# A change to a kernel

A Trainium2 kernel in Tile. Each change is traced through the code before it is run; then its result is given, and at the end why.

## The inputs

From the reference program:

~~~python
D_MODEL = 1024
BATCH = 1
SEQ = 1024
DEPTH = 1
DEC_BATCH = 8
DEC_SEQ = 8
PAST_LEN = 8192
PAGE_SIZE = 128
D_FF = 2816
POOL_WINDOWS = (2, 4, 8, 16)
N_POOL_GROUPS = 4
POOL_WIDTH = D_MODEL
POOL_GROUP = POOL_WIDTH // N_POOL_GROUPS
POOL_HIST = 16 - 1
SSD_EXPAND = 2
D_INNER = SSD_EXPAND * D_MODEL
SSD_HEAD_DIM = 64
N_SSD_HEADS = D_INNER // SSD_HEAD_DIM
N_SSD_GROUPS = 4
HEADS_PER_GROUP = N_SSD_HEADS // N_SSD_GROUPS
D_STATE = 128
CONV_WIDTH = 4
BC_DIM = N_SSD_GROUPS * D_STATE
CONV_DIM = D_INNER + 2 * BC_DIM
CHUNK = 128
N_BRANCHES = 2
IN_PROJ_DIM = POOL_WIDTH + D_INNER + CONV_DIM + N_SSD_HEADS + N_BRANCHES * D_MODEL
EPS = 1e-6
kernel_name = 'hybrid_pool_ssd_macaron_step'
~~~

The reference program's inputs, by name, type and shape:

~~~text
x_prompt: float32 [1, 1024, 1024]
x_sample: float32 [8, 8, 1024]
state_pool: float32 [1, 8, 15, 1024]
state_conv: float32 [1, 8, 3, 3072]
state_ssm: float32 [1, 8, 32, 64, 128]
norm_ffn1: float32 [1, 1024]
ffn1_w_in: float32 [1, 1024, 5632]
ffn1_w_out: float32 [1, 2816, 1024]
norm_mix: float32 [1, 1024]
w_in: float32 [1, 1024, 8224]
pool_w_group: float32 [1, 4, 256, 256]
pool_scale: float32 [1, 1024]
pool_w_out: float32 [1, 1024, 1024]
conv_w: float32 [1, 4, 3072]
conv_b: float32 [1, 3072]
dt_bias: float32 [1, 32]
a_log: float32 [1, 32]
d_skip: float32 [1, 32]
ssd_norm: float32 [1, 2048]
ssd_w_out: float32 [1, 2048, 1024]
w_o: float32 [1, 1024, 1024]
norm_ffn2: float32 [1, 1024]
ffn2_w_in: float32 [1, 1024, 5632]
ffn2_w_out: float32 [1, 2816, 1024]
norm_final: float32 [1024]
~~~

## The kernel

This version passes the check below. Parts that the changes do not touch are left out, as marked.

~~~python
from contextlib import ExitStack
import concourse.bass as bass
import concourse.tile as tile
from concourse import mybir
from concourse.masks import make_identity
from concourse._compat import with_exitstack
F32 = mybir.dt.float32
F32R = mybir.dt.float32r
I32 = mybir.dt.int32
AF = mybir.ActivationFunctionType
ALU = mybir.AluOpType
P = 128
D = 1024
KD = D // P
FF = 2816
NFF = FF // P
SEQ = 1024
NB, NT = 8, 8
NS = NB * NT
EPS = 1e-6
HIST = 15
CH = 128
NH, NG, HPG, HD, DS = 32, 4, 8, 64, 128
CONVD = 3072
OFF_U, OFF_Z, OFF_X, OFF_B, OFF_C = 0, 1024, 3072, 5120, 5632
OFF_DT, OFF_G0, OFF_G1 = 6144, 6176, 7200
HALVES = (0, 1)
NTOK = (512, 576)
PIECES = (((0, 512),), ((0, 288), (288, 576)), ((0, 256),), ((256, 576),))
HALF_OF = (0, 1, 1, 1)
NPAIR = (256, 288)
N_ACT, N_PAIR, N_BIG, N_PD = 42, 8, 3, 4
N_RAW, N_W = 6, 3
N_FX, N_S, N_PDF = 17, 4, 6
N_PLAIN, N_APART = (3, 2), 1
N_GATE = (6, 4)
PRODUCTS = (("1", 0), ("2", 1), ("6", 0), ("5", 2), ("7", 0), ("3", 2), ("4", 0))
STEP = (5.0, 3.8)
STEP_S = 1.0
POST, RIPE = 1.0, 3.0
GP = (1.5, 1.2)
HN_AT, HN_PACE = 25.0, 2.0
MP = 2.0
R_WAIT0 = 3.5
R_WAIT = 0.5
F_Y = 0.5
X1_AT = 4.0
T_AT, T_PACE = 2.0, 1.5
TURN_AT, CONST_AT = 60.0, 40.0
HP, HP_ST, HP_EV = 40, 0, 60
SETS = (((0,), (1,), (2,), (3,)), ((0, 1), (2,), (3,)))
PART_AT, PART_W, PART_PACE = 20.0, 4.0, 3.0
# ... lines 53 to 62 left out
):
    nc = tc.nc
    V, S, T, G = nc.vector, nc.scalar, nc.tensor, nc.gpsimd
    dma = nc.sync.dma_start
    cp = ctx.enter_context(tc.tile_pool(name="const", bufs=1))
    sp = ctx.enter_context(tc.tile_pool(name="work", bufs=2))
    dp = ctx.enter_context(tc.tile_pool(name="dram", bufs=1, space=bass.MemoryType.DRAM))
    uid = [0]
    def nm(s):
        uid[0] += 1
        return f"{s}_{uid[0]}"
    def act(shape=(P, 576), dt=F32, name="a"):
        return sp.tile(list(shape), dt, tag="act", bufs=N_ACT, name=nm(name))
    def pair(n, name="hl"):
        t = sp.tile([P, 2, 576], F32R, tag="pair", bufs=N_PAIR, name=nm(name))
        return t[:, 0, :n], t[:, 1, :n], t
    stage = {}
    def open_stage(name, npd):
        st = ExitStack()
        stage["p"] = st.enter_context(tc.tile_pool(name=name, bufs=2))
        stage["ps"] = st.enter_context(tc.tile_pool(name=name + "_psum", bufs=8, space=bass.MemoryType.PSUM))
        stage["npd"], stage["name"] = npd, name
        return st
    def big(dt=F32, name="b"):
        return stage["p"].tile([P, 4, 576], dt, tag="big", bufs=N_BIG, name=nm(name))
    def small(shape, name="s", bufs=2, dt=F32, pool=None):
        return (pool or stage["p"]).tile(list(shape), dt, tag=name, bufs=bufs, name=nm(name))
    def fx(dt=F32, name="x"):
        if stage["name"] == "mix":
            return act((P, 576), dt, name)
        return stage["p"].tile([P, 592], dt, tag="fx", bufs=N_FX, name=nm(name))
    def psum(tag="ps", name="ps"):
        npd = stage["npd"]
        return stage["ps"].tile([P, 512], F32, tag=tag, bufs=npd if tag == "pd" else 8 - npd, name=nm(name))
    pe = [0.0]
    chains = []
    class Chain:
        def __init__(self, gen, delay):
            self.gen, self.due, self.done = gen, pe[0] + delay, False
        def step(self):
            try:
                self.due = pe[0] + (next(self.gen) or 0.0)
            except StopIteration:
                self.done = True
                chains.remove(self)
    def start(gen, delay=0.0):
        c = Chain(gen, delay)
        chains.append(c)
        return c
    def later(delay, fn):
        def g():
            fn()
            return
            yield
        return start(g(), delay)
    def hold_back(d):
        for c in chains:
            c.due += d
    def finish(c):
        while not c.done:
            c.step()
    def tick():
        while chains:
            c = min(chains, key=lambda q: q.due)
            if c.due > pe[0]:
                return
            c.step()
    def mm(out, lhsT, rhs, start=True, stop=True, free=False):
        T.matmul(out, lhsT, rhs, start=start, stop=stop, skip_group_check=free)
        pe[0] += max(out.free_size(), 64) / 2400.0 * (1 if rhs.dtype == F32R else 4)
    def tr(out, in_, idn):
        T.transpose(out, in_, idn)
        pe[0] += 0.107
    def const(shape, src, name):
        t = cp.tile(list(shape), F32, tag=name, name=name)
        nc.scalar.dma_start(t, src)
        return t
    ident = cp.tile([P, P], F32, tag="ident", name="ident")
    make_identity(nc, ident)
    ones = cp.tile([P, P], F32, tag="ones", name="ones")
    G.memset(ones, 1.0)
    mhalf = cp.tile([P, 8], F32, tag="mhalf", name="mhalf")
    G.memset(mhalf, -0.5)
    rows = []
    def row_vec(src1d, n):
        rows.append((src1d, n))
        return sum(r[1] for r in rows[:-1])
# ... lines 150 to 160 left out
    cols = cp.tile([P, nr], F32, tag="cols", name="cols")
    def load_cols(lo_, hi_):
        rt = act((P, P), name="rows")
        at = 0
        for src, n in rows:
            if lo_ <= at < hi_:
                (dma if lo_ else nc.scalar.dma_start)(rt[at - lo_ : at - lo_ + n, :], src.rearrange("(k p) -> k p", p=P))
            at += n
        yield 8
        pt = psum("ps", "prow")
        tr(pt[:, : hi_ - lo_], rt[: hi_ - lo_, :], ident[: hi_ - lo_, : hi_ - lo_])
        V.tensor_copy(cols[:, lo_:hi_], pt[:, : hi_ - lo_])
    tri = cp.tile([P, P], F32, tag="tri", name="tri")
    strict = cp.tile([P, P], F32, tag="strict", name="strict")
    tri_s = cp.tile([NS, NS], F32, tag="tri_s", name="tri_s")
    strict_s = cp.tile([NS, NS], F32, tag="strict_s", name="strict_s")
    bsel = cp.tile([NS, NB], F32, tag="bsel", name="bsel")
    bsel3 = cp.tile([96, 4], F32, tag="bsel3", name="bsel3")
    invcnt = cp.tile([P, 16], F32, tag="invcnt", name="invcnt")
    dtb = cp.tile([NH, 1], F32, tag="dtb", name="dtb")
    Abc = cp.tile([P, NH], F32, tag="Abc", name="Abc")
    Dcol = cp.tile([P, 16], F32, tag="Dcol", name="Dcol")
    hp = [0]
    late = []
    def load_consts():
# ... lines 186 to 193 left out
        for hh in range(2):
# ... lines 195 to 199 left out
        yield 12
        S.activation(Abc, Abc, AF.Exp)
        V.tensor_scalar_mul(Abc, Abc, -1.0)
    xspill = [[dp.tile([P, NTOK[h]], F32, tag=f"xs{h}_{m}", name=f"xspill{h}_{m}") for m in range(KD)] for h in HALVES]
    accd = [[dp.tile([P, NTOK[h]], F32, tag=f"ac{h}_{m}", name=f"accd{h}_{m}") for m in range(KD)] for h in HALVES]
    acs_d = [dp.tile([4, NH, CH], F32, tag=f"acsd{h}", name=f"acsd{h}") for h in HALVES]
    acs_sd = dp.tile([NH, NS], F32, tag="acssd", name="acssd")
    cd_sd = dp.tile([NH, NB], F32, tag="cdsd", name="cdsd")
    dtd_sd = dp.tile([NS, NH], F32, tag="dtdsd", name="dtdsd")
    def spill(name, n):
        return [[dp.tile([P, NTOK[h]], F32, tag=f"{name}{h}_{k}", name=f"{name}{h}_{k}") for k in range(n)] for h in HALVES]
    convd, zd, gd, dhd, dld = (spill(*a) for a in (("cv", 24), ("zd", 16), ("gd", 16), ("dh", KD), ("dl", KD)))
    xnd = [dp.tile([P, NTOK[0]], F32, tag=f"xn{k}", name=f"xnd{k}") for k in range(KD)]
    dtp = [dp.tile([P, 576], F32, tag=f"dtp{h}", name=f"dtp{h}") for h in HALVES]
    ahead = {}
    def hold(t, src):
        G.tensor_copy(t[:1, :1], src)
    def load_w(w, k0, nk, c0, ncol=P, behind=None, keep=False):
        if (k0, c0) in ahead:
            return ahead.pop((k0, c0))
        if (w.tensor.name, k0, c0) in parted:
            nth[0] += 1
            out = []
            for t, src in zip(("wh", "wl"), parted[w.tensor.name, k0, c0]):
                if nth[0] % 2:
                    o = sp.tile([P, 4 * P], F32, tag="wraw", bufs=N_RAW, name=nm(t)).bitcast(F32R)
                else:
                    o = sp.tile([P, 4 * P], F32R, tag=t, bufs=N_W, name=nm(t))
# ... lines 228 to 231 left out
        raw, wh, wl = (sp.tile([P, 4 * P], d, tag=t, bufs=n, name=nm(t))[:, : nk * ncol]
# ... lines 233 to 240 left out
        if keep:
            to = [dp.tile([P, nk * P], F32, tag=nm("part"), name=nm("part")) for _ in range(2)]
# ... lines 243 to 247 left out
    def part(w, chunks, wait=PART_W, pace=PART_PACE):
        for k0, nk, c0 in chunks:
            t = fx(name="pr")[:, : nk * P]
            dma(t.rearrange("p (k c) -> p k c", c=P),
                w[k0 * P : (k0 + nk) * P, c0 : c0 + P].rearrange("(k p) c -> p k c", p=P))
            yield wait
            a = fx(F32R, "ph")[:, : nk * P]
            split(t, a, t.bitcast(F32R))
            to = [dp.tile([P, nk * P], F32, tag=nm("part"), name=nm("part")) for _ in range(2)]
# ... lines 257 to 260 left out
    def products(out, Wh, Wl, kk, cs, xs, k, nk):
        for ps_, (W, lo_) in enumerate(((Wh, False), (Wh, True), (Wl, False))):
            for (h, fh, fl), pts in zip(xs, out):
                X = (fl if lo_ else fh)[k]
                for pt, (a, b) in zip(pts, PIECES[h]):
                    mm(pt[:, : b - a], W[:, kk, cs], X[:, a:b],
                       start=(k == 0 and ps_ == 0), stop=(k == nk - 1 and ps_ == 2))
    def banks(xs, tag, name):
        return [[psum(tag, name) for _ in PIECES[x[0]]] for x in xs]
    def dense(w, rk0, nk, c0, xs, tag="pd", name="pd", keep=False):
        out = banks(xs, tag, name)
        for kb in range(0, nk, 4):
            n4 = min(4, nk - kb)
            wh, wl = load_w(w, rk0 + kb, n4, c0, keep=keep and xs[0][0] == 0)
            for kk in range(n4):
                products(out, wh, wl, kk, slice(0, P), xs, kb + kk, nk)
                tick()
        return out
    def dense2(w, rk0, c0, xs, tags=("pd", "pd"), name="pd"):
        wh, wl = load_w(w, rk0, 2, c0, 2 * P)
        for j in range(2):
            out = banks(xs, tags[j], name)
            for k in range(2):
                products(out, wh, wl, k, slice(j * P, (j + 1) * P), xs, k, 2)
            yield out
            tick()
    def split(src, hi, lo, scale=1.0):
        S.activation(hi, src, AF.Identity, scale=scale)
        if isinstance(scale, float) and scale == 1.0:
            V.tensor_tensor(lo, src, hi.bitcast(F32), op=ALU.subtract)
        else:
            V.scalar_tensor_tensor(lo, src, scale, hi.bitcast(F32), op0=ALU.mult, op1=ALU.subtract)
    def rsqrt(r, ss):
        G.tensor_tensor(r, ss, mhalf[: ss.shape[0], : ss.shape[1]], op=ALU.pow)
    def along(out, r, i, n=P):
        tr(out, r[:n, i : i + 1].broadcast_to([n, P]), ident[:n, :n])
    def rstd(tiles, h, count, out, pace=1.0):
        N = NTOK[h]
        nch = 4 + h
        s = act((P, N), name="ssq")
        for i, x in enumerate(tiles):
            if i == 0:
                S.activation(s, x, AF.Square)
            else:
                q = act((P, N), name="sq")
                S.activation(q, x, AF.Square)
                V.tensor_tensor(s, s, q, op=ALU.add)
            if i % 2:
                yield pace
        yield 2.0 * max(pace, 0.75)
        pt = psum("ps", "pss")
        for c in range(nch):
            n = P if c < 4 else NS
            mm(pt[:n, c : c + 1], s[:, c * P : c * P + n], ones[:, 0:1])
        sm = small((P, 3, 5), "rsm", 2, pool=sp)
        v = sm[:, 2, :nch]
        if h == 1:
            G.memset(sm[:, 2, 4:5], 1.0)
        V.tensor_scalar(sm[:, 2, :4], pt[:, :4], 1.0 / count, EPS, op0=ALU.mult, op1=ALU.add)
        if h == 1:
            V.tensor_scalar(sm[:NS, 2, 4:5], pt[:NS, 4:5], 1.0 / count, EPS, op0=ALU.mult, op1=ALU.add)
        rsqrt(sm[:, 0, :nch], v)
        yield R_WAIT0
        r = act((P, N), name="r")
        pr = psum("ps", "prb")
        for c in range(4):
            along(pr[:, c * P : (c + 1) * P], sm[:, 0], c)
        S.copy(r[:, :512], pr)
        if h == 1:
            along(pt[:, 64:128], sm[:, 0], 4, NS)
            S.copy(r[:, 512:], pt[:, 64:128])
        yield R_WAIT
        out.append(r)
        yield 1.5
    def scaled(out, pts, h, r):
        for pt, (a, b) in zip(pts, PIECES[h]):
            V.tensor_tensor(out[:, a:b], pt[:, : b - a], r[:, a:b], op=ALU.mult)
    def func(out, pts, h, f, scale=1.0):
        for pt, (a, b) in zip(pts, PIECES[h]):
            S.activation(out[:, a:b], pt[:, : b - a], f, scale=scale)
    def wino_weights(w, ka, kb, nk, ca, cb, raws=None):
# ... lines 342 to 344 left out
        def add(a, b, op, name):
            t = stage["p"].tile([P, 4 * P], F32, tag="wsum", bufs=N_S, name=nm(name))[:, : nk * P]
            with tc.high_priority(hp[0]):
                G.tensor_tensor(t, a, b, op=op)
            return t
        def parts(a):
            wh, wl = (sp.tile([P, 4 * P], F32R, tag=t, bufs=N_W, name=nm(t))[:, : nk * P] for t in ("wh", "wl"))
            with tc.high_priority(hp[0]):
                S.activation(wh, a, AF.Copy)
                V.tensor_tensor(wl, a, wh.bitcast(F32), op=ALU.subtract)
            return wh.rearrange("p (k c) -> p k c", c=P), wl.rearrange("p (k c) -> p k c", c=P)
# ... lines 356 to 366 left out
    def wino_raw(w, ka, kb, nk, ca, cb):
        out = []
        for k0, c0 in ((ka, ca), (kb, ca), (ka, cb), (kb, cb)):
            raw = sp.tile([P, 4 * P], F32, tag="wraw", bufs=N_RAW, name=nm("wraw"))[:, : nk * P]
            dma(raw.rearrange("p (k c) -> p k c", c=P), w[k0 * P : (k0 + nk) * P, c0 : c0 + P].rearrange("(k p) c -> p k c", p=P))
            out.append(raw)
        return out
    def wino(weights, nk, xs, after):
        banks = [[None] * 3 for _ in xs]
        for (p, b), (wh, wl) in zip(PRODUCTS, weights):
            for i, (h, X) in enumerate(xs):
# ... lines 378 to 396 left out
                tick()
    def combine(h, xn, hi, lo, hl, X, pace):
        n = NPAIR[h]
        f, s_ = slice(0, n), slice(n, 2 * n)
# ... lines 401 to 404 left out
        def sub(out, a, b):
            G.tensor_tensor(out, a, b, op=ALU.subtract)
        def put(src, p, a=None, b=None):
            both = None
            if a is None:
                t = act((P, 576), F32R, "X")
                a, b = t[:, f], t[:, s_]
                both = t[:, : 2 * n].rearrange("p (a b) -> p a b", a=2)
            S.activation(a, src, AF.Copy)
            V.tensor_tensor(b, src, a.bitcast(F32), op=ALU.subtract)
            X[p].append((a, b) if h else both)
# ... lines 416 to 433 left out
    def ffn_in(wi, ff, xs):
        out = {}
        def after0(p, i, bk):
            A, B, C = bk
# ... lines 438 to 444 left out
            def halves(o, x):
                G.tensor_tensor(o, x[:, f], x[:, s_], op=ALU.add)
# ... lines 447 to 467 left out
        def after(p, i, bk):
# ... lines 469 to 472 left out
            A, B, C = (b[:, :n] if b is not None else None for b in bk)
# ... lines 474 to 481 left out
                V.tensor_tensor(g1, B, o["t1"], op=ALU.add)
# ... lines 483 to 511 left out
    def operands(prep, plain):
        X, behind = [{}, {}], []
        for h in HALVES:
            finish(prep[h][0])
            x = prep[h][1][0]
            gen = combine(h, x[3], x[1], x[2], x[4], X[h], T_PACE)
            def first(gen):
                for p in gen:
                    if p is None:
                        return
                    yield p
# ... lines 523 to 528 left out
    def ffn(wi, wo, prep, after, half=None, side=None):
        def plain(x):
            for ff in range(N_PLAIN[x[0]]):
                ffn_in_plain(wi, ff, x)
        X = operands(prep, plain)
# ... lines 534 to 544 left out
        for h in HALVES:
            N = NTOK[h]
# ... lines 547 to 577 left out
            after(h, xt)
    def rest(c, gen):
        finish(c)
        yield from gen
    hdram = [[dp.tile([P, NTOK[h]], F32, tag=f"hd{h}_{k}", name=f"hd{h}_{k}") for k in range(NFF)] for h in HALVES]
    def blocks_of(h):
        bl = [(x_prompt[0, (4 * h + i) * P : (4 * h + i + 1) * P, :], i * P, P) for i in range(4)]
        if h == 1:
            bl.append((x_sample.rearrange("b t d -> (b t) d"), 512, NS))
        return bl
    def load_x(h, out):
        N = NTOK[h]
# ... lines 590 to 656 left out
    def norm_parts(xt, h, gi, out, pace=1.0, away=None):
        N = NTOK[h]
        rr = []
# ... lines 660 to 690 left out
    def mix_dt(h, xs):
        N = NTOK[h]
# ... lines 693 to 698 left out
        def chain():
# ... lines 700 to 732 left out
            pa = psum("ps", "pacs")
            mm(pa[:, 0:128], tri, dA[:, :128])
            mm(pa[:, 128:256], strict, dA[:, :128])
            mm(pa[:, 256:384], ones, dA[:, :128])
            mm(pa[:, 384:512], dA[:, :128], tri)
            afm = t2[:, 320:448]
            V.tensor_copy(acs[:, :128], pa[:, 0:128])
            S.activation(dtd, pa[:, 128:256], AF.Exp)
            S.activation(cd, pa[:, 256:384], AF.Exp)
            V.tensor_copy(afm, pa[:, 384:512])
            dma(acs_d[h].rearrange("c h l -> (c h) l"), afm)
            V.tensor_tensor(dtd, dtd, dt[:, :128], op=ALU.mult)
            if h == 1:
                ps_ = psum("ps", "pacss")
                ds_ = dA[:NS, 128:160]
                mm(ps_[:NS, 0:32], tri_s, ds_)
                mm(ps_[:NS, 32:64], strict_s, ds_)
                mm(ps_[:NH, 64:128], ds_, tri_s)
                mm(ps_[:NH, 128:136], ds_, bsel)
                V.tensor_copy(acs[:NS, 128:160], ps_[:NS, 0:32])
                S.activation(q[:NS, 128:160], ps_[:NS, 32:64], AF.Exp)
                V.tensor_tensor(q[:NS, 128:160], q[:NS, 128:160], dt[:NS, 128:160], op=ALU.mult)
                sfm = t2[:NH, 448:576]
                V.tensor_copy(sfm[:, 0:64], ps_[:NH, 64:128])
                S.activation(sfm[:, 64:72], ps_[:NH, 128:136], AF.Exp)
                dma(acs_sd, sfm[:, 0:64])
# ... lines 759 to 762 left out
    uhist = cp.tile([P, KD, HIST], F32, tag="uhist", name="uhist")
    chist = cp.tile([P, 24, 3], F32, tag="chist", name="chist")
    W = w_in[0]
    BASE = {"c": OFF_X, "u": OFF_U, "z": OFF_Z, "g": OFF_G0}
    BEFORE = {"c": 3, "u": HIST, "z": 0, "g": 0}
    work, hists, poster, hurry = [], {}, [None], [False]
    def post(gen):
        work.append((pe[0] + RIPE, gen))
    def post_gate(h, i, x):
        S.activation(x, x, AF.Tanh, scale=0.5)
        dma(gd[h][i], x)
        yield POST
    def post_z(h, i, x):
        S.activation(x, x, AF.Silu)
        dma(zd[h][i], x)
        yield POST
    def post_conv(h, ct, raw, new):
        N = NTOK[h]
        t = fx(name="ct")
        parts = [(t[:, :512], lambda j: raw[:, j : j + 512])]
        if h == 1:
            raws = small((P, NB, 3 + NT), "crs", 2)
            G.tensor_copy(raws[:, :, :3], hists["c"][:, ct, :].rearrange("p (b r) -> p b r", r=3))
            G.tensor_copy(raws[:, :, 3:], new)
            parts.append((t[:, 512:576].rearrange("p (b t) -> p b t", t=NT), lambda j: raws[:, :, j : j + NT]))
        w = [cols[:, i_cw[j] + ct : i_cw[j] + ct + 1] for j in range(4)]
        for o, f in parts:
            S.activation(o, f(0), AF.Identity, bias=cols[:, i_cb + ct : i_cb + ct + 1], scale=w[0])
        yield POST
        for j in range(1, 4):
            for o, f in parts:
                V.scalar_tensor_tensor(o, f(j), w[j], o, op0=ALU.mult, op1=ALU.add)
            yield POST
        S.activation(t[:, :N], t[:, :N], AF.Silu)
        dma(convd[h][ct], t[:, :N])
        yield POST / 2
    def post_u(h, k, raw, smp):
        N = NTOK[h]
        w = 2 << (k // 2)
        cur = raw
        curs = smp[0] if h == 1 else None
        sh, q = 1, 0
        while sh < w:
            nx = fx(name="us")
            V.tensor_tensor(nx[:, 2 * sh - 1 : HIST + 512], cur[:, 2 * sh - 1 : HIST + 512],
                            cur[:, sh - 1 : HIST + 512 - sh], op=ALU.add)
            if h == 1:
                nxs = smp[1 + q]
                V.tensor_tensor(nxs[:, :, 2 * sh - 1 :], curs[:, :, 2 * sh - 1 :],
                                curs[:, :, sh - 1 : HIST + NT - sh], op=ALU.add)
                curs, q = nxs, 1 - q
            yield POST
            cur = nx
            sh *= 2
        dd = fx(name="dd")
        V.scalar_tensor_tensor(dd[:, :512], cur[:, HIST : HIST + 512], 1.0 / w, raw[:, HIST : HIST + 512],
                               op0=ALU.mult, op1=ALU.subtract)
        if h == 0:
            V.tensor_tensor(dd[:, : w - 1], cur[:, HIST : HIST + w - 1], invcnt[:, : w - 1], op=ALU.mult)
            V.tensor_tensor(dd[:, : w - 1], dd[:, : w - 1], raw[:, HIST : HIST + w - 1], op=ALU.subtract)
        else:
            V.scalar_tensor_tensor(dd[:, 512:576].rearrange("p (b t) -> p b t", t=NT), curs[:, :, HIST:], 1.0 / w,
                                   smp[0][:, :, HIST:], op0=ALU.mult, op1=ALU.subtract)
        yield POST
        dh = fx(F32R, "dh")
        split(dd[:, :N], dh[:, :N], dd[:, :N].bitcast(F32R))
        dma(dhd[h][k], dh[:, :N].bitcast(F32))
        dma(dld[h][k], dd[:, :N])
        yield POST
    def sample_hist():
# ... lines 833 to 844 left out
    def done(kind, i, h, raw):
        H, N = BEFORE[kind], NTOK[h]
# ... lines 847 to 855 left out
        new = raw[:, H + 512 : H + 576].rearrange("p (b t) -> p b t", t=NT)
        smp = None
        if kind == "c":
            if h == 1:
                smp = new
                state_out(kind, i, raw[:, 512:579])
            post(post_conv(h, i, raw, smp))
        else:
            if h == 1:
                smp = hists.pop(("u", i))
                G.tensor_copy(smp[0][:, :, HIST:], new)
                state_out(kind, i, raw[:, 512:591])
            post(post_u(h, i, raw, smp))
    outs = {}
    def ct0(i):
        return 16 + i % 4 if i >= 16 else i // 2
    def state_out(kind, i, rows_):
        n = rows_.shape[1]
        def put():
            key = kind, (ct0(i) if kind == "c" else i // 2)
            if key not in outs:
                outs[key] = fx(name="so"), []
            t, got = outs[key]
            at = i // 20 if i >= 16 else i % 2
            pt = psum("ps", "pst8")
            tr(pt[:n, :P], rows_, ident)
            S.copy(t[:n, at * P : at * P + P], pt[:n, :P])
            got.append(i)
            yield POST
            if len(got) < 2:
                return
            segs = ((0, P, 16 + i % 4), (P, P, 20 + i % 4)) if i >= 16 else ((0, 2 * P, i // 2 * 2),)
            new_p, new_s, last_ = (new_pool_p, new_pool_s, NT) if kind == "u" else (new_conv_p, new_conv_s, 3)
            for c0, nc_, t0 in segs:
                cs, cd_ = slice(c0, c0 + nc_), slice(t0 * P, t0 * P + nc_)
                dma(new_p[0, 0, :, cd_], t[: n - 64, cs])
                for b in range(NB):
                    r1 = n - 64 + (b + 1) * NT
                    dma(new_s[0, b, (7 if kind == "u" else 0) :, cd_], t[r1 - last_ : r1, cs])
        post(put())
    def proj_pair(kind, ia, ib, xs):
        H, c0 = BEFORE[kind], BASE[kind]
        out = {}
        hurry[0] = True
        while len(work) > 4:
            poster[0].step()
        hurry[0] = False
        if kind == "u":
            t = act((P, 256), name="spin")
            dma(t[:120, :256], state_pool[0].rearrange("b r d -> (b r) d")[:, ia * P : ia * P + 256])
            def turn():
                for q, i in enumerate((ia, ib)):
                    smp = fx(name="urs")[:, :552].rearrange("p (q b r) -> p q b r", q=3, b=NB)
                    smp = [smp[:, q_] for q_ in range(3)]
                    pt = psum("ps", "puh")
                    tr(pt[:, :120], t[:120, q * P : (q + 1) * P], ident[:120, :120])
                    S.copy(smp[0][:, :, :HIST], pt[:, :120].rearrange("p (b r) -> p b r", r=HIST))
                    hists["u", i] = smp
            later(6.0, turn)
        def after(p, i, bk):
            h = xs[i][0]
            n = NPAIR[h]
            f, s_ = slice(0, n), slice(n, 2 * n)
            if p == "1":
                out[i] = {"a": fx(name="ra"), "b": fx(name="rb")}
                if h == 0:
                    out[i].update(t=fx(name="t"), v=fx(name="v"))
            o = out[i]
            a, b = o["a"], o["b"]
            af, as_, bf, bs = a[:, H : H + n], a[:, H + n : H + 2 * n], b[:, H : H + n], b[:, H + n : H + 2 * n]
            A, B, C = bk
# ... lines 927 to 932 left out
        def leave(p, h, n, o, af, as_, bf, bs, *bk):
            f, s_ = slice(0, n), slice(n, 2 * n)
            A, B, C = bk
            if h == 1:
                A, B, C = (x[:, :n] if x is not None else None for x in bk)
# ... lines 938 to 972 left out
    def in_proj(prep):
        dts = []
        def plain(x):
            h = x[0]
            dts.append(mix_dt(h, [x]))
            for i in range(N_GATE[h]):
                pg = dense(W, 0, KD, OFF_G0 + i * P, [x], name="pg0")[0]
                t = fx(name="t0")
                func(t, pg, h, AF.Tanh, 0.5)
                dma(gd[h][i], t[:, : NTOK[h]])
        X = operands(prep, plain)
        both = [(h, X[h]) for h in HALVES]
        last = [False]
        def worker():
            while work or not last[0]:
                if work and (last[0] or hurry[0] or work[0][0] <= pe[0]):
                    yield from work.pop(0)[1]
                else:
                    yield 1.0
# ... lines 992 to 1010 left out
    def load_d(h, k):
        out = []
        for src in (dhd, dld):
            t = act((P, NTOK[h]), F32R, "d")
            dma(t.bitcast(F32), src[h][k])
            out.append(t)
        return out
# ... lines 1018 to 1026 left out
    def turn():
        for h in HALVES:
            yield from turn_x(h)
# ... lines 1030 to 1034 left out
    def side():
        yield from part(ffn1_w_out[0], out01)
        yield from part(ffn2_w_in[0], [(kb, 4, c0 + ff * P) for ff in range(N_PLAIN[0]) for kb in (0, 4) for c0 in (0, FF)])
        yield from part(w_o[0], [(kb, 4, m * P) for m in range(KD) for kb in (0, 4)])
# ... lines 1039 to 1044 left out
    def reload(h):
        t = []
        for m in range(KD):
            x_ = act((P, NTOK[h]), name="xr")
            dma(x_, xspill[h][m])
            t.append(x_)
        return t
    early = {0: dict(enumerate(ahead_d)), 1: {}}
    def pool_branch(h):
        N = NTOK[h]
        fh, fl = [None] * KD, [None] * KD
        d = early[h]
        def fetch_d(gi):
            for k in (2 * gi, 2 * gi + 1):
                if k not in d:
                    d[k] = load_d(h, k)
# ... lines 1061 to 1080 left out
    def spread(Bf, xs4):
        out = []
        for i in range(2):
            tok = slice(512 + 32 * i, 544 + 32 * i)
            xr = act((P, 5, 96), name="xr")
            S.copy(xr[:, :4, :].rearrange("p j (r t) -> p j r t", r=3), xs4[:, :, tok].unsqueeze(2).broadcast_to([P, 4, 3, 32]))
            S.copy(xr[:, 4, :].rearrange("p (r t) -> p r t", r=3), Bf[:, tok].unsqueeze(1).broadcast_to([P, 3, 32]))
            out.append(xr)
        return out
    def sample_part(g, i, xr, dtd3):
# ... lines 1091 to 1102 left out
        bb = act((P, 4, P), F32R, "bblk")[:96]
        V.tensor_tensor(bb, B3.bitcast(F32).unsqueeze(1).broadcast_to([96, 4, P]),
                        bsel3.unsqueeze(2).broadcast_to([96, 4, P]), op=ALU.mult)
        return X3, bb
    def ssd_a(h, g, c, Bf, Cf, xs4, dts, h0s):
        dt, acs, dtd, cd, cdp = dts
        smp = c == 4
        L = NS if smp else CH
        t0 = 512 if smp else c * CH
        tok = slice(t0, t0 + L)
        hc = c * NH + g * HPG
        hcs = slice(hc, hc + HPG)
        nq = 1 if smp else 2
        hq = HPG // nq
        abs_ = []
        for q in range(nq):
            ab = act((P, hq, L), name="ab")
            if smp:
                dma(ab, acs_sd[g * HPG : (g + 1) * HPG].partition_broadcast(P))
            else:
                r0 = g * HPG + q * hq
                dma(ab, acs_d[h][c, r0 : r0 + hq].partition_broadcast(P))
            abs_.append(ab)
        if smp:
            xrs = spread(Bf, xs4)
            h0s.update({i: load_state(g, u) for i, u in enumerate(UNITS[:3])})
        yield
        px = psum("ps", "pxT")
        for j in range(4):
            tr(px[:L, j * P : (j + 1) * P], xs4[:, j, tok], ident)
        pb = psum("ps", "pcb")
        mm(pb[:L, 0:L], Bf[:, tok], Cf[:, tok])
        if not smp:
            tr(pb[:L, 128:256], Bf[:, tok], ident)
        cbm = small((P, P), "cbm", 2)
        V.tensor_tensor(cbm[:L, :L], pb[:L, :L], tri_s if smp else tri, op=ALU.mult)
        btok = None
        if not smp:
            btok = small((P, P), "btok", 2)
            S.copy(btok, pb[:, 128:256])
        xp = act((P, 512), name="xdt")
        V.tensor_tensor(xp[:L, :].rearrange("p (h d) -> p h d", d=HD), px[:L, :].rearrange("p (h d) -> p h d", d=HD),
                        dt[:L, hcs].unsqueeze(2).broadcast_to([L, HPG, HD]), op=ALU.mult)
        if smp:
            xd = []
            for i, xr in enumerate(xrs):
                yield STEP_S
                xd.append(sample_part(g, i, xr, cdp[1]))
        else:
            xd = act((P, 512), name="xd")
            V.tensor_tensor(xd[:L, :].rearrange("p (h d) -> p h d", d=HD), px[:L, :].rearrange("p (h d) -> p h d", d=HD),
                            dtd[:L, hcs].unsqueeze(2).broadcast_to([L, HPG, HD]), op=ALU.mult)
        G.tensor_tensor(xs4[:, :, tok], xs4[:, :, tok], Dcol[:, g * 4 : g * 4 + 4].unsqueeze(2).broadcast_to([P, 4, L]), op=ALU.mult)
        ea = act((P, 4, L), name="ea")
        for q, ab in enumerate(abs_):
            av = ab.rearrange("p (q h) l -> p q h l", h=2)
            ev = ea[:, q * (hq // 2) : (q + 1) * (hq // 2), :]
            for hh in range(2):
                S.activation(ev[hh * HD : (hh + 1) * HD], av[hh * HD : (hh + 1) * HD, :, hh, :], AF.Exp)
            for i in range(hq):
                S.activation(ab[:L, i, :], ab[:L, i, :], AF.Relu, bias=acs[:L, hc + q * hq + i : hc + q * hq + i + 1], scale=-1.0)
            S.activation(ab[:L], ab[:L], AF.Exp, scale=-1.0)
            V.tensor_tensor(ab[:L], ab[:L], cbm[:L, :L].unsqueeze(1).broadcast_to([L, hq, L]), op=ALU.mult)
        return abs_, xp, xd, ea, btok, L, tok
    UNITS = [(pr, bh) for bh in range(2) for pr in range(4)]
    def load_state(g, u):
        gp = g * 4 + u[0]
        t = act((P, 4, P), name="h0")
        dma(t, state_ssm[0, u[1] * 4 : u[1] * 4 + 4, 2 * gp : 2 * gp + 2].rearrange("b h p n -> (h p) b n"))
        return t
    def ssd_b(h, g, c, a, hold, Cf, y4, dts, h0s):
        dt, acs, dtd, cd, cdp = dts
        abs_, xp, xd, ea, btok, L, tok = a
        smp = c == 4
        hc = c * NH + g * HPG
        hcs = slice(hc, hc + HPG)
        ysl = y4[:, :, tok]
        first = h == 0 and c == 0
        if smp:
            units = UNITS
            def turn(h0):
                pt = psum("ps", "ph0T")
                for b in range(4):
                    tr(pt[:, b * P : (b + 1) * P], h0[:, b, :], ident)
                hT = act((P, 4, P), name="h0T")
                S.copy(hT.rearrange("p b n -> p (b n)"), pt)
                return hT
            hTs = {}
            yield STEP_S
            for i, (pr, bh) in enumerate(units):
# ... lines 1193 to 1202 left out
                V.tensor_tensor(hv, hv, pn, op=ALU.add)
                dst = new_ssm_s[0, bh * 4 : bh * 4 + 4, 2 * gp : 2 * gp + 2].rearrange("b h p n -> (h p) b n")
                dma(dst, h0)
                if pr == 3:
                    po = psum("ps", "pyos")
                    for q in range(4):
                        for b in range(4):
                            mm(po[b * 32 : (b + 1) * 32, q * P : (q + 1) * P], Cf[:, 512 + bh * 32 : 544 + bh * 32], hTs[q][:, b, :])
                    hTs = {}
                    yt = act((P, 512), name="yt")
# ... lines 1213 to 1220 left out
        elif not first:
            po = psum("ps", "pyo")
            for pr in range(4):
                mm(po[:, pr * L : (pr + 1) * L], hold[:, pr * P : (pr + 1) * P], Cf[:, tok])
        py = psum("ps", "pyd")
        for i in range(HPG):
            m_ = abs_[i // abs_[0].shape[1]][:L, i % abs_[0].shape[1], :]
            hh = slice((i % 2) * HD, (i % 2 + 1) * HD)
            mm(py[hh, (i // 2) * L : (i // 2 + 1) * L], xp[:L, i * HD : (i + 1) * HD], m_)
        pyv = py[:, : 4 * L].rearrange("p (q l) -> p q l", l=L)
        if first:
            V.tensor_tensor(ysl, ysl, pyv, op=ALU.add)
        else:
# ... lines 1234 to 1236 left out
            G.tensor_tensor(ysl, ysl, ea, op=ALU.add)
    def ssd_st(h, g, c, a, dts):
        cd = dts[3]
        btok, xd = a[4], a[2]
        hc = c * NH + g * HPG
        hold = hstate[g]
        if c == 4:
            return None
        pst = psum("ps", "pst")
        mm(pst, btok, xd)
        hn_ = act((P, 512), name="hst")
        with tc.high_priority(HP_ST):
            if hold is None:
                S.copy(hn_, pst)
            else:
                G.tensor_tensor(hn_.rearrange("p (h d) -> p h d", d=HD), hold.rearrange("p (h d) -> p h d", d=HD),
                                cd[:, hc : hc + HPG].unsqueeze(2).broadcast_to([P, HPG, HD]), op=ALU.mult)
                V.tensor_tensor(hn_, hn_, pst, op=ALU.add)
        hstate[g] = hn_
        return hold
    def ssd_group(h, g, Bf, Cf, xs4, dts, zs):
        y4 = xs4
        prev, h0s = None, {}
        step = STEP[h]
        for c in range(4 + h):
            ga = ssd_a(h, g, c, Bf, Cf, xs4, dts, h0s)
            next(ga)
            if c == 3:
                for j in range(4):
                    z = act((P, NTOK[h]), name="z")
                    dma(z, zd[h][g * 4 + j])
                    zs.append(z)
            yield step
            if prev:
                prev += (ssd_st(h, g, *prev, dts),)
            a = yield from ga
            yield step
            if prev:
                yield from ssd_b(h, g, *prev, Cf, y4, dts, h0s)
            prev = (c, a)
        yield step
        yield from ssd_b(h, g, *prev, ssd_st(h, g, *prev, dts), Cf, y4, dts, h0s)
        if h == 1:
            pt = psum("ps", "pfin")
            for j in range(4):
                tr(pt[:, j * P : (j + 1) * P], hstate[g][:, j * P : (j + 1) * P], ident)
            fo = act((P, 512), name="fin")
            S.copy(fo, pt)
            dma(new_ssm_p[0, 0, g * HPG : (g + 1) * HPG].rearrange("(q h) p n -> (h p) q n", h=2),
                fo.rearrange("p (q n) -> p q n", n=P))
    def gating(h, g, y4, zs, out):
        N = NTOK[h]
        for j in range(4):
            (G if j % 2 and (h, g) != (1, NG - 1) else V).tensor_tensor(y4[:, j, :N], y4[:, j, :N], zs[j], op=ALU.mult)
            yield GP[0]
        rr = []
        yield from rstd([y4[:, j, :N] for j in range(4)], h, 512, rr, GP[0])
        while h * NG + g - 2 >= freed[0]:
            yield 1.0
        yh, yl = [], []
# ... lines 1297 to 1306 left out
    def fetch(h, g):
        N = NTOK[h]
        Bf, Cf = (small((P, 576), "bc", 4)[:, :N] for _ in range(2))
        xs4 = big(name="xs4")
        dma(Bf, convd[h][16 + g])
        dma(Cf, convd[h][20 + g])
        for j in range(4):
            dma(xs4[:, j, :N], convd[h][4 * g + j])
        return Bf, Cf, xs4
# ... lines 1316 to 1319 left out
        cdp = dtd3 = None
# ... lines 1321 to 1330 left out
    def scan():
        todo = [(h, g) for h in HALVES for g in range(NG)]
        dts = [fetch_dts(0)]
        cur = fetch(*todo[0])
        for i, (h, g) in enumerate(todo):
            if (h, g) == (0, 1):
                dts.append(fetch_dts(1))
            nxt = fetch(*todo[i + 1]) if i + 1 < len(todo) else None
            yn, zs = [], []
            yield from ssd_group(h, g, *cur, dts[h], zs)
            gated[h, g] = start(gating(h, g, cur[2], zs, yn), GP[1]), yn
            cur = nxt
    cs = start(scan())
    def scanned(h, g):
        while (h, g) not in gated:
            cs.step()
        finish(gated[h, g][0])
        return gated[h, g][1][0]
    def ynorm(h, gs):
        ys = [scanned(h, g) for g in gs]
        return h, sum((y[1] for y in ys), []), sum((y[2] for y in ys), [])
    def ssd_out(h, gs, acc):
        yn = ynorm(h, gs)
        for m in range(KD):
# ... lines 1355 to 1364 left out
    def merge(h, gs, acc):
        N = NTOK[h]
        t1 = [None] * KD
        merged = [0]
        def head():
            for m in range(KD):
                t1[m], ac = act((P, N), name="t1"), act((P, N), name="ac")
                dma(t1[m], gd[h][KD + m])
                dma(ac, accd[h][m])
                yield MP
                V.scalar_tensor_tensor(acc[m], t1[m], 1.0, acc[m], op0=ALU.add, op1=ALU.mult)
                G.tensor_tensor(acc[m], acc[m], ac, op=ALU.add)
                merged[0] += 1
# ... lines 1378 to 1380 left out
        for m in range(KD):
# ... lines 1382 to 1385 left out
            with tc.high_priority(HP_EV):
                for pt, (a, b) in zip(pb, PIECES[h]):
                    V.scalar_tensor_tensor(t1[m][:, a:b], t1[m][:, a:b], 1.0, pt[:, : b - a], op0=ALU.add, op1=ALU.mult)
            V.tensor_tensor(t1[m], t1[m], acc[m], op=ALU.add)
            split(t1[m], a_, b_, 0.5)
            mh.append(a_)
            ml.append(b_)
        freed[0] += len(gs)
        return mh, ml
    def out_proj(h, mh, ml):
        N = NTOK[h]
# ... lines 1397 to 1422 left out
        acc = [None] * KD
# ... lines 1424 to 1439 left out
    def turn_out(g, q, i, tag="ps"):
        h, _, c0, n = parts[g][i]
        pt = psum(tag, "ptf")
        for k in range(4):
            tr(pt[:n, k * P : (k + 1) * P], xf[g][q * 4 + k][:, c0 : c0 + n], ident)
        junk, t = fx(name="junk")[:, :512], act((P, 512), name="xtok")
        S.activation(junk[:n], pt[:n], AF.Square, accum_out=fss[g][:n, q, i : i + 1])
        V.tensor_tensor(t[:n], pt[:n], nfb[q][:n], op=ALU.mult)
        heads[g].append(t)
    def final_head(g):
        if not nfb:
            for q in range(2):
                nfb.append(act((P, 512), name="nfb"))
                dma(nfb[q], norm_final[q * 512 : (q + 1) * 512].partition_broadcast(P))
        fss.append(small((P, 4, 6), "fss", 2, pool=sp))
        if g == 1:
            G.memset(fss[g], 1.0)
        yield 1.0
        for i in range(len(parts[g])):
            turn_out(g, 0, i)
            yield 0.7 if g else 1.5
# ... lines 1461 to 1486 left out
    def half2(g, xt):
        xf.append(xt)
        fin.append(start(final_head(g)))
    def after2(g, xt):
        finish(fin[-1])
        fin.append(start(final(g)))
# ... lines 1493 to 1496 left out
_INS = ['x_prompt', 'x_sample', 'state_pool', 'state_conv', 'state_ssm', 'norm_ffn1', 'ffn1_w_in',
# ... lines 1498 to 1500 left out
_OUTS = [((1, 1024, 1024), 'float32'), ((8, 8, 1024), 'float32'), ((1, 1, 15, 1024), 'float32'),
         ((1, 1, 3, 3072), 'float32'), ((1, 1, 32, 64, 128), 'float32'), ((1, 8, 15, 1024), 'float32'),
         ((1, 8, 3, 3072), 'float32'), ((1, 8, 32, 64, 128), 'float32')]
def _constants():
    import numpy as np
    i = np.arange(128)
    tri = (i[:, None] <= i[None, :]).astype(np.float32)
    strict = (i[:, None] > i[None, :]).astype(np.float32)
    j = np.arange(64)
    same = j[:, None] // 8 == j[None, :] // 8
    tri_s = (same & (j[:, None] <= j[None, :])).astype(np.float32)
    strict_s = (same & (j[:, None] > j[None, :])).astype(np.float32)
    bsel = (j[:, None] // 8 == np.arange(8)[None, :]).astype(np.float32)
    inv = (1.0 / np.arange(1, 17)).astype(np.float32)
    return {"tri": tri, "strict": strict, "tri_s": tri_s, "strict_s": strict_s, "bsel": bsel, "invcnt": inv}
def kernel(**inputs):
# ... lines 1517 to 1524 left out
    for name, a in named:
        arrays[f"in_{name}_dram"] = a
        args.append(nc.dram_tensor(f"in_{name}_dram", a.shape, _mybir.dt.from_np(a.dtype), kind="ExternalInput").ap())
    for i, (shape, dtype) in enumerate(_OUTS):
        dt = _mybir.dt.from_np(_np.dtype(dtype))
        args.append(nc.dram_tensor(f"out_{i}_dram", shape, dt, kind="ExternalOutput").ap())
# ... lines 1531 to 1535 left out
~~~

## The check

Each version is built for the chip and then run in the instruction-level simulator with its race detector on. The run must end, and the outputs must be finite and agree with the reference within bounds. A version can fail by a data race, a semaphore race, a deadlock, NaN or inf, wrong values, a read of memory that it has not written, or a refusal by the build. The simulator fills memory that was never written with NaN and refuses most reads of bytes that still belong to an earlier tile. Tile gives a tile its slot at its first write; tiles of one tag take their slots in the order in which the code first writes them, while other ready work may be reordered; a deadlock over slots is found when the kernel is built. The race detector takes semaphore waits and drains, with what follows from them, as order. Queue order serves between TensorE's matmuls and transposes, except in the row-tile case below; on another engine it does not order a compute instruction's write after an earlier compute instruction's read, whatever the distance. It also counts as data races, when nothing orders them, two engines on one PSUM bank and 32-partition quadrant, reads included; two matmuls from different row tiles of one tiling mode into one bank and quadrant; and two Pool instructions in which different Q7 cores both read or both write the same 16 partitions, the cores being counted from each operand's start partition. A wait on an engine's compute instruction covers its earlier compute instructions. Most reads of SBUF or PSUM bytes last written under another tensor's name are refused, padding included.

## Change 1, to the kernel above

~~~diff
--- before.py
+++ after.py
@@ -36,9 +36,9 @@
 N_GATE = (6, 4)
 PRODUCTS = (("1", 0), ("2", 1), ("6", 0), ("5", 2), ("7", 0), ("3", 2), ("4", 0))
 STEP = (5.0, 3.8)
-STEP_S = 1.0
-POST, RIPE = 1.0, 3.0
-GP = (1.5, 1.2)
+STEP_S, Z_UNIT = 1.0, 4
+POST, RIPE, RIPE_2 = 1.0, 3.0, 1.5
+GP, G_WAIT = (1.5, 1.2), 2.5
 HN_AT, HN_PACE = 25.0, 2.0
 MP = 2.0
 R_WAIT0 = 3.5
@@ -294,7 +294,7 @@
         G.tensor_tensor(r, ss, mhalf[: ss.shape[0], : ss.shape[1]], op=ALU.pow)
     def along(out, r, i, n=P):
         tr(out, r[:n, i : i + 1].broadcast_to([n, P]), ident[:n, :n])
-    def rstd(tiles, h, count, out, pace=1.0):
+    def rstd(tiles, h, count, out, pace=1.0, wait=0.0):
         N = NTOK[h]
         nch = 4 + h
         s = act((P, N), name="ssq")
@@ -307,7 +307,7 @@
                 V.tensor_tensor(s, s, q, op=ALU.add)
             if i % 2:
                 yield pace
-        yield 2.0 * max(pace, 0.75)
+        yield wait + 2.0 * max(pace, 0.75)
         pt = psum("ps", "pss")
         for c in range(nch):
             n = P if c < 4 else NS
@@ -736,7 +736,7 @@
             mm(pa[:, 256:384], ones, dA[:, :128])
             mm(pa[:, 384:512], dA[:, :128], tri)
             afm = t2[:, 320:448]
-            V.tensor_copy(acs[:, :128], pa[:, 0:128])
+            V.tensor_scalar_mul(acs[:, :128], pa[:, 0:128], -1.0)
             S.activation(dtd, pa[:, 128:256], AF.Exp)
             S.activation(cd, pa[:, 256:384], AF.Exp)
             V.tensor_copy(afm, pa[:, 384:512])
@@ -749,7 +749,7 @@
                 mm(ps_[:NS, 32:64], strict_s, ds_)
                 mm(ps_[:NH, 64:128], ds_, tri_s)
                 mm(ps_[:NH, 128:136], ds_, bsel)
-                V.tensor_copy(acs[:NS, 128:160], ps_[:NS, 0:32])
+                V.tensor_scalar_mul(acs[:NS, 128:160], ps_[:NS, 0:32], -1.0)
                 S.activation(q[:NS, 128:160], ps_[:NS, 32:64], AF.Exp)
                 V.tensor_tensor(q[:NS, 128:160], q[:NS, 128:160], dt[:NS, 128:160], op=ALU.mult)
                 sfm = t2[:NH, 448:576]
@@ -766,8 +766,8 @@
     BASE = {"c": OFF_X, "u": OFF_U, "z": OFF_Z, "g": OFF_G0}
     BEFORE = {"c": 3, "u": HIST, "z": 0, "g": 0}
     work, hists, poster, hurry = [], {}, [None], [False]
-    def post(gen):
-        work.append((pe[0] + RIPE, gen))
+    def post(gen, ripe=RIPE):
+        work.append((pe[0] + ripe, gen))
     def post_gate(h, i, x):
         S.activation(x, x, AF.Tanh, scale=0.5)
         dma(gd[h][i], x)
@@ -793,8 +793,10 @@
             for o, f in parts:
                 V.scalar_tensor_tensor(o, f(j), w[j], o, op0=ALU.mult, op1=ALU.add)
             yield POST
-        S.activation(t[:, :N], t[:, :N], AF.Silu)
-        dma(convd[h][ct], t[:, :N])
+        post(conv_out(h, ct, t[:, :N]), RIPE_2)
+    def conv_out(h, ct, t):
+        S.activation(t, t, AF.Silu)
+        dma(convd[h][ct], t)
         yield POST / 2
     def post_u(h, k, raw, smp):
         N = NTOK[h]
@@ -808,7 +810,7 @@
                             cur[:, sh - 1 : HIST + 512 - sh], op=ALU.add)
             if h == 1:
                 nxs = smp[1 + q]
-                V.tensor_tensor(nxs[:, :, 2 * sh - 1 :], curs[:, :, 2 * sh - 1 :],
+                G.tensor_tensor(nxs[:, :, 2 * sh - 1 :], curs[:, :, 2 * sh - 1 :],
                                 curs[:, :, sh - 1 : HIST + NT - sh], op=ALU.add)
                 curs, q = nxs, 1 - q
             yield POST
@@ -823,7 +825,8 @@
         else:
             V.scalar_tensor_tensor(dd[:, 512:576].rearrange("p (b t) -> p b t", t=NT), curs[:, :, HIST:], 1.0 / w,
                                    smp[0][:, :, HIST:], op0=ALU.mult, op1=ALU.subtract)
-        yield POST
+        post(u_out(h, k, dd, N), RIPE_2)
+    def u_out(h, k, dd, N):
         dh = fx(F32R, "dh")
         split(dd[:, :N], dh[:, :N], dd[:, :N].bitcast(F32R))
         dma(dhd[h][k], dh[:, :N].bitcast(F32))
@@ -858,14 +861,16 @@
         if kind == "c":
             if h == 1:
                 smp = new
+            post(post_conv(h, i, raw, smp))
+            if h == 1:
                 state_out(kind, i, raw[:, 512:579])
-            post(post_conv(h, i, raw, smp))
         else:
             if h == 1:
                 smp = hists.pop(("u", i))
                 G.tensor_copy(smp[0][:, :, HIST:], new)
+            post(post_u(h, i, raw, smp))
+            if h == 1:
                 state_out(kind, i, raw[:, 512:591])
-            post(post_u(h, i, raw, smp))
     outs = {}
     def ct0(i):
         return 16 + i % 4 if i >= 16 else i // 2
@@ -917,7 +922,8 @@
             n = NPAIR[h]
             f, s_ = slice(0, n), slice(n, 2 * n)
             if p == "1":
-                out[i] = {"a": fx(name="ra"), "b": fx(name="rb")}
+                new = act if len(xs) == 1 else fx
+                out[i] = {"a": new(name="ra"), "b": new(name="rb")}
                 if h == 0:
                     out[i].update(t=fx(name="t"), v=fx(name="v"))
             o = out[i]
@@ -1105,7 +1111,7 @@
                         bsel3.unsqueeze(2).broadcast_to([96, 4, P]), op=ALU.mult)
         return X3, bb
     def ssd_a(h, g, c, Bf, Cf, xs4, dts, h0s):
-        dt, acs, dtd, cd, cdp = dts
+        dt, nacs, dtd, cd, cdp = dts
         smp = c == 4
         L = NS if smp else CH
         t0 = 512 if smp else c * CH
@@ -1118,10 +1124,10 @@
         for q in range(nq):
             ab = act((P, hq, L), name="ab")
             if smp:
-                dma(ab, acs_sd[g * HPG : (g + 1) * HPG].partition_broadcast(P))
+                for hh in range(2):
+                    dma(ab[:, hh * 4 : hh * 4 + 4], acs_sd[g * HPG + hh : (g + 1) * HPG : 2].partition_broadcast(P))
             else:
-                r0 = g * HPG + q * hq
-                dma(ab, acs_d[h][c, r0 : r0 + hq].partition_broadcast(P))
+                dma(ab, acs_d[h][c, g * HPG + q : (g + 1) * HPG : 2].partition_broadcast(P))
             abs_.append(ab)
         if smp:
             xrs = spread(Bf, xs4)
@@ -1154,15 +1160,13 @@
                             dtd[:L, hcs].unsqueeze(2).broadcast_to([L, HPG, HD]), op=ALU.mult)
         G.tensor_tensor(xs4[:, :, tok], xs4[:, :, tok], Dcol[:, g * 4 : g * 4 + 4].unsqueeze(2).broadcast_to([P, 4, L]), op=ALU.mult)
         ea = act((P, 4, L), name="ea")
-        for q, ab in enumerate(abs_):
-            av = ab.rearrange("p (q h) l -> p q h l", h=2)
-            ev = ea[:, q * (hq // 2) : (q + 1) * (hq // 2), :]
-            for hh in range(2):
-                S.activation(ev[hh * HD : (hh + 1) * HD], av[hh * HD : (hh + 1) * HD, :, hh, :], AF.Exp)
-            for i in range(hq):
-                S.activation(ab[:L, i, :], ab[:L, i, :], AF.Relu, bias=acs[:L, hc + q * hq + i : hc + q * hq + i + 1], scale=-1.0)
-            S.activation(ab[:L], ab[:L], AF.Exp, scale=-1.0)
-            V.tensor_tensor(ab[:L], ab[:L], cbm[:L, :L].unsqueeze(1).broadcast_to([L, hq, L]), op=ALU.mult)
+        for hh in range(2):
+            av = abs_[0][:, hh * 4 : hh * 4 + 4] if smp else abs_[hh]
+            S.activation(ea[hh * HD : (hh + 1) * HD], av[hh * HD : (hh + 1) * HD], AF.Exp)
+            for i in range(4):
+                S.activation(av[:L, i, :], av[:L, i, :], AF.Exp, bias=nacs[:L, hc + 2 * i + hh : hc + 2 * i + hh + 1])
+            V.scalar_tensor_tensor(av[:L], av[:L], 1.0, cbm[:L, :L].unsqueeze(1).broadcast_to([L, 4, L]),
+                                   op0=ALU.min, op1=ALU.mult)
         return abs_, xp, xd, ea, btok, L, tok
     UNITS = [(pr, bh) for bh in range(2) for pr in range(4)]
     def load_state(g, u):
@@ -1170,7 +1174,7 @@
         t = act((P, 4, P), name="h0")
         dma(t, state_ssm[0, u[1] * 4 : u[1] * 4 + 4, 2 * gp : 2 * gp + 2].rearrange("b h p n -> (h p) b n"))
         return t
-    def ssd_b(h, g, c, a, hold, Cf, y4, dts, h0s):
+    def ssd_b(h, g, c, a, hold, Cf, y4, dts, h0s, zs):
         dt, acs, dtd, cd, cdp = dts
         abs_, xp, xd, ea, btok, L, tok = a
         smp = c == 4
@@ -1203,6 +1207,8 @@
                 V.tensor_tensor(hv, hv, pn, op=ALU.add)
                 dst = new_ssm_s[0, bh * 4 : bh * 4 + 4, 2 * gp : 2 * gp + 2].rearrange("b h p n -> (h p) b n")
                 dma(dst, h0)
+                if i == Z_UNIT:
+                    load_z(h, g, zs)
                 if pr == 3:
                     po = psum("ps", "pyos")
                     for q in range(4):
@@ -1224,7 +1230,7 @@
                 mm(po[:, pr * L : (pr + 1) * L], hold[:, pr * P : (pr + 1) * P], Cf[:, tok])
         py = psum("ps", "pyd")
         for i in range(HPG):
-            m_ = abs_[i // abs_[0].shape[1]][:L, i % abs_[0].shape[1], :]
+            m_ = abs_[0][:L, i % 2 * 4 + i // 2, :] if smp else abs_[i % 2][:L, i // 2, :]
             hh = slice((i % 2) * HD, (i % 2 + 1) * HD)
             mm(py[hh, (i // 2) * L : (i // 2 + 1) * L], xp[:L, i * HD : (i + 1) * HD], m_)
         pyv = py[:, : 4 * L].rearrange("p (q l) -> p q l", l=L)
@@ -1254,6 +1260,11 @@
                 V.tensor_tensor(hn_, hn_, pst, op=ALU.add)
         hstate[g] = hn_
         return hold
+    def load_z(h, g, zs):
+        for j in range(4):
+            z = act((P, NTOK[h]), name="z")
+            dma(z, zd[h][g * 4 + j])
+            zs.append(z)
     def ssd_group(h, g, Bf, Cf, xs4, dts, zs):
         y4 = xs4
         prev, h0s = None, {}
@@ -1261,21 +1272,18 @@
         for c in range(4 + h):
             ga = ssd_a(h, g, c, Bf, Cf, xs4, dts, h0s)
             next(ga)
-            if c == 3:
-                for j in range(4):
-                    z = act((P, NTOK[h]), name="z")
-                    dma(z, zd[h][g * 4 + j])
-                    zs.append(z)
+            if c == 3 and h == 0:
+                load_z(h, g, zs)
             yield step
             if prev:
                 prev += (ssd_st(h, g, *prev, dts),)
             a = yield from ga
             yield step
             if prev:
-                yield from ssd_b(h, g, *prev, Cf, y4, dts, h0s)
+                yield from ssd_b(h, g, *prev, Cf, y4, dts, h0s, zs)
             prev = (c, a)
         yield step
-        yield from ssd_b(h, g, *prev, ssd_st(h, g, *prev, dts), Cf, y4, dts, h0s)
+        yield from ssd_b(h, g, *prev, ssd_st(h, g, *prev, dts), Cf, y4, dts, h0s, zs)
         if h == 1:
             pt = psum("ps", "pfin")
             for j in range(4):
@@ -1290,7 +1298,7 @@
             (G if j % 2 and (h, g) != (1, NG - 1) else V).tensor_tensor(y4[:, j, :N], y4[:, j, :N], zs[j], op=ALU.mult)
             yield GP[0]
         rr = []
-        yield from rstd([y4[:, j, :N] for j in range(4)], h, 512, rr, GP[0])
+        yield from rstd([y4[:, j, :N] for j in range(4)], h, 512, rr, GP[0], G_WAIT)
         while h * NG + g - 2 >= freed[0]:
             yield 1.0
         yh, yl = [], []
@@ -1386,7 +1394,7 @@
             with tc.high_priority(HP_EV):
                 for pt, (a, b) in zip(pb, PIECES[h]):
                     V.scalar_tensor_tensor(t1[m][:, a:b], t1[m][:, a:b], 1.0, pt[:, : b - a], op0=ALU.add, op1=ALU.mult)
-            V.tensor_tensor(t1[m], t1[m], acc[m], op=ALU.add)
+            (V if h else G).tensor_tensor(t1[m], t1[m], acc[m], op=ALU.add)
             split(t1[m], a_, b_, 0.5)
             mh.append(a_)
             ml.append(b_)
~~~

### Trace

**Step 1. The hunks in order.**
- Constants: adds `Z_UNIT` 4, `RIPE_2` 1.5 and `G_WAIT` 2.5.
- `rstd`: a `wait` before the `pss` bank is taken; only `gating` passes it.
- `chain`: `acs` is written with factor -1.0 from `pa` and `ps_`. The DRAM copies `acs_d` and `acs_sd` keep their sign.
- `post`: optional `ripe`. `post_conv` and `post_u` end by posting `conv_out` and `u_out`, so fx tiles `ct` and `dd` live longer.
- `post_u`: the sample window add goes to `G`.
- `done`: the state job is posted after the conv or u job.
- `proj_pair`: `ra` and `rb` come from `act` when `len(xs) == 1`.
- `ssd_a`: heads in each `ab` become even/odd, Relu+Exp becomes biased Exp, and min is fused with the mask.
- `ssd_b`: takes `zs`, calls `load_z` at unit 4, and indexes `abs_` differently.
- `ssd_group`: z is loaded at c == 3 only for h 0.
- `merge`: the add goes to `G` for h 0.

**Step 2. Sign of acs.** Before, the value was exp(-relu(acs_s - ab_l)), that is exp(min(0, ab_l - acs_s)). Now `bias=nacs` holds -acs_s and scale is the default 1, giving exp(ab_l - acs_s), then `op0=ALU.min` with 1.0. Since exp is monotone, min(exp(x), 1) = exp(min(x, 0)). The `ab` side reads `acs_d`, filled from `afm`, still a plain copy of `pa[:, 384:512]`; `acs_sd` comes from `sfm[:, 0:64]`, also plain. For h 1 both column ranges are negated: `acs[:, :128]` and `acs[:NS, 128:160]`. `ea` needs exp(+acs) and reads `av` before the loop overwrites it. Printed `ssd_b` lines unpack `acs` but do not use it; parts of `chain`, `fetch_dts` and `ssd_b` are left out and not guessed at.

**Step 3. Can exp overflow?** For l < s, ab_l - acs_s is positive, since `Abc` is negated after Exp. With large dt it can pass 88 over 128 tokens, and Exp may give inf. What follows? min(inf, 1) = 1, then times `cbm`, which is 0 there because `tri` keeps s <= l. The product is 0, not NaN, because min comes first. The inf would stand only in the in-place `av` between two instructions. The input magnitudes are not printed. The stated check asks for finite outputs, and this value does not reach one; a stricter check on intermediates remains a residual risk.

**Step 4. Head order, prompt.** nq = 2, hq = 4. With g = 0, q = 0 the slice `0:8:2` gives heads 0,2,4,6; q = 1 gives `1:8:2`, heads 1,3,5,7. With g = 3, q = 1: `25:32:2` gives 25,27,29,31, in bounds, four rows of 128. Slot i of half hh is head 2i+hh; the bias column is `hc + 2 * i + hh`, which matches. `ea[hh*64:...]` at pair i takes head 2i+hh, as before. In `ssd_b`, i = 5 reads `abs_[1][:L, 2, :]`, head 5, against `xp` columns of head 5. i = 0 reads `abs_[0]`, slot 0; i = 7 reads `abs_[1]`, slot 3. All agree.

**Step 5. Head order, sample.** nq = 1 and `ab` is [P, 8, 64]. Two DMAs fill slots 0..3 (even) and 4..7 (odd), so the tile is fully written. `av = abs_[0][:, hh*4:hh*4+4]`. Reader index `i % 2 * 4 + i // 2`: i = 3 gives 5, the second odd head, head 3; i = 7 gives 7, head 7. Mask `cbm[:64, :64]` broadcasts to [64, 4, 64], equal to `av[:L]`. Correct.

**Step 6. Legality of the fused op.** `V.scalar_tensor_tensor` has `av` and `cbm` in SBUF, both starting at partition 0. The Trainium skill's Vector page warns about two SBUF inputs in different quadrants; here they start in the same one. The biased Exp uses a [L,1] fp32 operand at partition 0. The `ea` Exp moves rows 64..127 to rows 64..127. `tensor_scalar_mul` reads one PSUM operand on Vector, allowed.

**Step 7. Pool additions.** `nxs` and `curs` are slices of `urs`, an SBUF fx tile. sh = 1 writes smp[1] columns 1.. from smp[0]; sh = 2 writes smp[2] columns 3.. from smp[1] columns 3.. and 1..20; sh = 4 writes smp[1] again after sh = 2 read it. Is that write after read ordered? The sh = 4 add reads smp[2], which sh = 2 wrote; Tile waits on that producer, which covers its reads too. sh = 8 reads smp[1] columns 15.. and 7..14, written from 7. Every operand spans 128 partitions from 0, so each Q7 core stays on its own rows. In `merge`, `t1[m]` and `acc[m]` are SBUF tiles: `acc[m]` is already an operand of `G.tensor_tensor` and `t1` comes from `act`. No PSUM reaches `G`.

**Step 8. The work queue.** Can a posted second half be lost? The worker loops `while work or not last[0]`; `post` appends before the generator returns, so the next test sees it. `conv_out` and `u_out` both contain yields, so they are generators. The `hurry` loop: six c items; popping c0a, c1a exchanges each for an output job; pa leaves five, c0b and c1b keep five, pb leaves four. It ends at [o0a, o1a, o0b, o1b].

**Step 9. fx slots.** At that point four `ct` or `dd` tiles are live. The next pair adds ra, rb, t, v for h 0, ra, rb for h 1, and two `urs` for u: 12, plus one `dh`: 13 of 17. In the hurried u case: two h 1 raws, two `urs`, two old `dd`, two `us`, a new `dd` and a `so` make 10. No printed state exceeds 17, though `leave` is partly left out.

**Step 10. Width of act for ra/rb.** `act` gives 576 columns, fx 592. For c the slice reaches 579 and for u 591, which would not fit. Who calls with one half? The calls in `in_proj` are left out. `N_GATE = (6, 4)` makes gates the uneven kind, and with H = 0 a gate needs 512 or 576 columns, which fits. This rests partly on unseen lines.

**Step 11. State order and z.** `put` only reads `raw`, as do `post_conv` and `post_u`; swapping them changes no bytes. For h 1, c = 4 is always the last `prev`, its loop covers i = 0..7, and i == 4 calls `load_z` once, before `gating` starts. For h 0, c == 3 occurs once. `zs` has four entries either way. The z tiles are taken later than before, so they do not raise the act count later on.

**Step 12. rstd wait.** `s` is held 2.5 longer in PE time, while `pss` is taken after the wait. No PSUM bank is held during the delay. Act tiles are 42; the total cannot be formed from printed lines.

**Step 13. Weighing.** No printed line gives a fault. The riskiest new access is the unclamped Exp, closed by `op0=ALU.min` ahead of the mask multiply. The remaining doubts are the 576-column tiles and slots under the new order. A pass is forecast.

Verdict before the run: it passes the check (chance of passing: 77 in 100).

### Result

The version produced NaN or inf.

~~~text
NonfiniteError: dt.float32@ab_3239_17775_set+256:[[512, 128], [1, 128]]_acted has 180 nonfinite elements, 1.0986328125%
~~~

## Trying a fix

Step 3 found it as its residual risk: the biased Exp itself is checked. Offset 256, with 128 columns on 128 partitions, is slot 2 of a prompt `ab`; its 180 nonfinite elements of 16384 make 1.0986328125%. The exponent must be capped at 0 before Exp.

~~~diff
--- before.py
+++ after.py
@@ -1165,7 +1165,8 @@
             S.activation(ea[hh * HD : (hh + 1) * HD], av[hh * HD : (hh + 1) * HD], AF.Exp)
             for i in range(4):
-                S.activation(av[:L, i, :], av[:L, i, :], AF.Exp, bias=nacs[:L, hc + 2 * i + hh : hc + 2 * i + hh + 1])
-            V.scalar_tensor_tensor(av[:L], av[:L], 1.0, cbm[:L, :L].unsqueeze(1).broadcast_to([L, 4, L]),
-                                   op0=ALU.min, op1=ALU.mult)
+                V.tensor_scalar(av[:L, i, :], av[:L, i, :], nacs[:L, hc + 2 * i + hh : hc + 2 * i + hh + 1], 0.0,
+                                op0=ALU.add, op1=ALU.min)
+            S.activation(av[:L], av[:L], AF.Exp)
+            V.tensor_tensor(av[:L], av[:L], cbm[:L, :L].unsqueeze(1).broadcast_to([L, 4, L]), op=ALU.mult)
         return abs_, xp, xd, ea, btok, L, tok
     UNITS = [(pr, bh) for bh in range(2) for pr in range(4)]
~~~

The Vector engine now adds the negated `acs` column and caps the sum at 0, so Exp receives nothing positive and returns at most about 1. The negated `acs`, even/odd head order and z order stay. No tile is added, so slot counts hold. `ea` still reads `av` first, an order that Tile keeps. The remaining risk is a second fault hidden after the scan's first chunks, such as a race or a wrong value in the h 1 path. Chance of passing: 84 in 100.

The patched version passed the check.

The run confirms that the cap before Exp removes the nonfinite values and that the hidden fault feared in the forecast did not show; the patched version was not run on a chip. The patch cures the overflow itself, since the exponent is now at most 0. It gives up the biased Exp and the `op0=ALU.min` fusion with the mask, and adds four capping instructions per `hh` on Vector. No other Exp gave a nonfinite value in that run. The other hunks passed only together.

## Why change 1 failed

The rule is the check's own: "NaN or inf" is a failure in itself, and the simulator names the tile written, here an intermediate. Before the change `AF.Relu` with `scale=-1.0` made the argument of `AF.Exp, scale=-1.0` harmless for masked elements too.

On a chip (not run) likely only the checker objects: min(inf, 1) is 1, and `cbm` is 0 there, so the product is 0.

The trace in hindsight. Step 3 went wrong in its verdict. It derived the overflow correctly, "Exp may give inf", then read the check as asking only for finite outputs and left "a stricter check on intermediates" as a residual risk. The check's list of failures does not limit "NaN or inf" to outputs. Step 13 named this access the riskiest, yet closed it with `op0=ALU.min`, which runs after the write.

Step 8 is also false on its own assumed list. Each job is popped before it runs. After pa the list is c0b, c1b, pb, o0a, o1a, five entries. Popping c0b leaves four, so `while len(work) > 4` stops with c0b suspended and c1b and pb still queued, not at four output jobs. Step 9 starts its slot count from that wrong state.

The head mapping in steps 4 and 5 holds.

To carry over. When a change moves a clamp from before an Exp to after it, bound the Exp's own argument over masked elements too, because this check rejects an inf at the Exp that writes it.
